# Two-layer encoder with grouped-query attention and a mixture-of-experts feed-forward

A Trainium2 kernel in raw Bass, and a series of changes to it. Each change is traced through the code, then its result is given.

The kernel runs `DEPTH` = 2 layers over 256 tokens, each an attention stage followed by a gather, expert and scatter stage. Every engine has its own program: SP and Pool start most of the DMAs, PE does the matmuls and transposes into the eight banks of `ps`, the Activation engine (ACT) does squares, logarithms, exponentials and copies, and DVE does reductions, norms, softmax scaling and routing. Small per-token values such as `ms`, `rstd`, `hs`, `hm`, `hr` and `rc` are column ranges of the one buffer `stat`. The engines are ordered only by counted semaphores, with wait values computed from counters such as the layer, the head group `g` or the score unit `u`. On DVE the helper `step` makes the engine wait for its own instruction before it goes on.

## The inputs

The reference program's inputs, by name, type and shape:

~~~text
x: float32 [1, 256, 1024]
ln_mix: float32 [2, 1024]
w_qkv: float32 [2, 1024, 1536]
q_norm: float32 [2, 64]
k_norm: float32 [2, 64]
w_o: float32 [2, 1024, 1024]
rel_bias: float32 [16, 32]
sinks: float32 [1, 16]
ln_ffn: float32 [2, 1024]
w_group: float32 [2, 1024, 4]
w_expert: float32 [2, 1024, 16]
w1: float32 [2, 16, 1024, 512]
w3: float32 [2, 16, 1024, 512]
w2: float32 [2, 16, 512, 1024]
~~~

## The kernel

This version passes the check below. Parts that the changes do not touch are left out, as marked.

~~~python
from contextlib import ExitStack
import concourse.bass as bass
import numpy as np
from concourse import mybir
F32 = mybir.dt.float32
I32 = mybir.dt.int32
ALU = mybir.AluOpType
ACT = mybir.ActivationFunctionType
AX = mybir.AxisListType.X
P = 128
D = 1024
SEQ = 256
TT = SEQ // P
KB = D // P
DEPTH = 2
HEADS, KV_HEADS, HD = 16, 4, 64
NQ, NKV = HEADS * HD, KV_HEADS * HD
SCALE = HD ** -0.5
EPS = 1e-6
NEG = -1e30
WINDOW = 128
BUCKETS = 32
GROUPS, PER_GROUP = 4, 4
EXPERTS = GROUPS * PER_GROUP
DE = 512
FB = DE // P
PAIRS = EXPERTS // 2
SLOTS = 32
ROUNDS = P // SLOTS
QUARTERS = 4
UNIT = 4096
LOGITS = GROUPS + EXPERTS
REL = 2 * SEQ
STEPS = 2 * TT
SLICES = 2 * STEPS
DUOS = 2 * SLICES
def shape_constants():
    i = np.arange(P)
    ident = np.eye(P, dtype=np.float32)
    before = (i[:, None] < i[None, :]).astype(np.float32)
    slot = np.broadcast_to(np.arange(SLOTS, dtype=np.float32), (P, SLOTS))
    place_no = slot + np.float32(1.0)
# ... lines 43 to 45 left out
    pos = np.arange(SEQ)
    ang = np.stack([(pos // 64).astype(np.float32)[:, None] * freqs, (pos % 64).astype(np.float32)[:, None] * freqs], 1)
    rope = np.stack([np.cos(ang), np.sin(ang)], 0).astype(np.float32)
    rope = rope.reshape(2, TT, P, 2 * half).transpose(2, 0, 1, 3).reshape(P, -1)
    table = np.concatenate([ident, ident[:, ::-1], before, slot, place_no, group, rope], 1).astype(np.float32)
    rel = np.arange(REL) - (SEQ - 1)
    n = np.abs(rel)
    nb = BUCKETS // 2
    exact = nb // 2
    large = exact + (np.log(np.maximum(n, 1).astype(np.float32) / np.float32(exact))
                     / np.float32(np.log(128 / exact)) * np.float32(nb - exact)).astype(np.int32)
    bucket = np.where(rel > 0, nb, 0) + np.where(n < exact, n, np.minimum(large, nb - 1))
    spread = np.zeros((BUCKETS + 1, REL), np.float32)
    spread[bucket, np.arange(REL)] = 1.0 / SCALE
    spread[BUCKETS, n > WINDOW] = 1.0 / SCALE
    return table, spread
def encoder(nc, x, ln_mix, w_qkv, q_norm, k_norm, w_o, rel_bias, sinks, ln_ffn, w_group, w_expert,
            w1, w3, w2, table, spread, out):
    with ExitStack() as ctx:
        def sb(name, shape, dt=F32):
            return ctx.enter_context(nc.sbuf_tensor(name, shape, dt))
        def sem(name):
            return ctx.enter_context(nc.semaphore(name))
        x_sb = sb("x_sb", [P, TT, D])
        ring = sb("ring", [P, 6, UNIT])
        attw = sb("attw", [P, 5, UNIT])
        work = sb("work", [P, UNIT])
        TABLE = table.shape[1]
        consts = sb("consts", [P, TABLE])
        ones = sb("ones", [P, P])
        ropet = sb("ropet", [P, 2, 2, TT, HD])
        wr = sb("wr", [P, KB, LOGITS])
        gqk = sb("gqk", [P, DEPTH, 2, HD])
        gains = sb("gains", [P, 2 * DEPTH, KB])
        sink = sb("sink", [P, HEADS])
        stat = sb("stat", [P, 119])
        posm = sb("posm", [P, TT, EXPERTS])
        comb = sb("comb", [P, TT, EXPERTS])
        flag = sb("flag", [P, DEPTH], I32)
        ps = ctx.enter_context(nc.psum_tensor("ps", [P, 8, 512], F32))
        bias_dram = nc.dram_tensor("bias_rows", (HEADS, REL), F32, kind="Internal").ap()
        o = 0
        ident, o = consts[:, o:o + P], o + P
        flip, o = consts[:, o:o + P], o + P
        before, o = consts[:, o:o + P], o + P
        slot_no, o = consts[:, o:o + SLOTS], o + SLOTS
        place_no, o = consts[:, o:o + SLOTS], o + SLOTS
        group_no, o = consts[:, o:o + EXPERTS], o + EXPERTS
        rope_raw = consts[:, o:TABLE].rearrange("p (w t a s) -> p w t a s", w=2, t=TT, a=2)
        def w13_view(unit):
            return unit.rearrange("p (e k f) -> p e k f", e=2, k=KB // 2)
        def w2_view(unit):
            return unit.rearrange("p (e k f) -> p e k f", e=2, k=FB // 2)
        def ring_w13(which, kh):
            return w13_view(ring[:, 2 * which + kh, :])
        def ring_w2(kh):
            return w2_view(ring[:, 4 + kh, :])
        wqkv = [attw[:, u, :].rearrange("p (k f) -> p k f", k=KB) for u in range(3)]
        wo = attw[:, 3:5, :].rearrange("p u f -> p (u f)").rearrange("p (b f) -> p b f", b=KB)
        def odd_w13(which, kh):
            return w13_view(attw[:, 2 * which + kh, :])
        def odd_w2(kh):
            return ring_w2(1) if kh else w2_view(attw[:, 4, :])
        vv = attw[:, 0, 0:512].rearrange("p (t c) -> p t c", t=TT)
        kT = attw[:, 0, 512:1024].rearrange("p (a t) -> p a t", a=2)
# ... lines 111 to 116 left out
        oT = work[:, 0:2048].rearrange("p (b t) -> p b t", b=KB)
        t0, t1, t2, sq = (work[:, 2048 + 512 * n:2560 + 512 * n] for n in range(4))
        square_dump = work[:, 2048:3072]
        bias_sb = [ring[:, 5, 512 * b:512 * b + 512].rearrange("p (h k) -> p h k", h=2) for b in range(4)]
# ... lines 121 to 123 left out
        rel_rows = work[0:HEADS, 128:128 + BUCKETS]
        rel_t = posm[0:BUCKETS + 1, 0, :]
        xg = work[:, 0:2048].rearrange("p (k c) -> p k c", k=KB)
        y_sb = work[:, 2048:3072]
        h_sb = work[:, 3072:3584]
        hT = work[:, 3584:4096].rearrange("p (k s) -> p k s", k=FB)
        ropet_flat = ropet.rearrange("p w c t d -> p (w c t d)")
        pg = ropet_flat[:, 0:256].rearrange("p (t e s) -> p t e s", t=TT, e=PER_GROUP)
        pc = ropet_flat[:, 256:384].rearrange("p (t e s) -> p t e s", t=TT, e=2)
        pcT = ropet_flat[:, 384:512]
        rt = [work[:, 2048 + 64 * n:2112 + 64 * n] for n in range(14)]
        top_at = work[:, 3840:3840 + 8 * 2 * TT].bitcast(mybir.dt.uint32)
        ssq, ms, root, rstd, log = stat[:, 0:2], stat[:, 2:4], stat[:, 4:6], stat[:, 6:8], stat[:, 103:105]
        near = stat[:, 105:107]
        ms_r2 = stat[:, 8:10]
        hs_even, hm, hr = (stat[:, 10 + 8 * n:18 + 8 * n] for n in range(3))
        hs_odd, hl, hn = stat[:, 95:103], stat[:, 103:111], stat[:, 111:119]
        q_scale = stat[:, 63:95].rearrange("p (t h) -> p t h", t=TT)
        mx, nb, sm, sd, se, rc, rs = (stat[:, 34 + 4 * n:38 + 4 * n].rearrange("p (b h) -> p b h", b=2) for n in range(7))
        x_landed = [sem(f"x_landed{tt}") for tt in range(TT)]
        table_landed, small_landed = sem("table_landed"), sem("small_landed")
        turn_landed, spread_landed, wr_landed = sem("turn_landed"), sem("spread_landed"), sem("wr_landed")
        wkv_landed = [sem(f"wkv_landed{kh}") for kh in range(2)]
        wq_landed = [sem(f"wq_landed{a}") for a in range(2)]
        wo_landed = sem("wo_landed")
        even_landed = [sem(f"even_landed{u}") for u in range(5)]
        odd_landed = [sem(f"odd_landed{u}") for u in range(5)]
        last_landed = sem("last_landed")
        bias_written, out_written = sem("bias_written"), sem("out_written")
        bias_landed = [sem(f"bias_landed{b}") for b in range(4)]
        consts_set, gains_turned, gains_ready = sem("consts_set"), sem("gains_turned"), sem("gains_ready")
        bias_made, bias_copied, rope_ready = sem("bias_made"), sem("bias_copied"), sem("rope_ready")
        squared, ms_ready, ms_log, root_ready, rstd_ready = (sem("squared"), sem("ms_ready"), sem("ms_log"), sem("root_ready"),
                                                             sem("rstd_ready"))
        xt_done, xt_copied = sem("xt_done"), sem("xt_copied")
        qkv_done, sq_done, hms_ready, hms_log, hroot_ready = (sem("qkv_done"), sem("sq_done"), sem("hms_ready"), sem("hms_log"),
                                                              sem("hroot_ready"))
        qkn_ready, turned, turn_copied = sem("qkn_ready"), sem("turned"), sem("turn_copied")
        scored, max_ready, exp_done, p_ready = sem("scored"), sem("max_ready"), sem("exp_done"), sem("p_ready")
        pt_done, pt_copied, pv_done, o_copied = sem("pt_done"), sem("pt_copied"), sem("pv_done"), sem("o_copied")
        wo_done, attn_added = sem("wo_done"), sem("attn_added")
        logits_done, exp_in, exp_out, sel_ready = sem("logits_done"), sem("exp_in"), sem("exp_out"), sem("sel_ready")
        pos_done, routed, flag_ready = sem("pos_done"), sem("routed"), sem("flag_ready")
        tile_summed = sem("tile_summed")
        seeded, x_scaled = sem("seeded"), sem("x_scaled")
        moe_out_dve, moe_out_act = sem("moe_out_dve"), sem("moe_out_act")
# ... lines 170 to 191 left out
        SMALL = 16 * 5
# ... lines 193 to 196 left out
        def duo_place(u):
            step, b = divmod(u, 4)
            a, tt = divmod(step, 2)
            return tt, 8 * a + 4 * (b % 2) + 2 * (b // 2)
        def more_rounds(eng, L):
            eng.wait_ge(flag_ready, L + 1)
            return eng.value_load(flag[0:1, L:L + 1], min_val=0, max_val=1)
        block = ctx.enter_context(nc.Block())
        @block.sync
        def _(sp):
            def load_wqkv(L, u):
                c = (NQ, 0, 512)[u]
                src = w_qkv[L].rearrange("(k p) f -> p k f", p=P)[:, :, c:c + 512]
                if u == 0:
                    for kh in range(2):
                        sp.dma_start(wqkv[u][:, 4 * kh:4 * kh + 4, :], src[:, 4 * kh:4 * kh + 4, :]).then_inc(wkv_landed[kh], 16)
                else:
                    sp.dma_start(wqkv[u], src).then_inc(wq_landed[u - 1], 16)
            def load_wo(L, a):
                wov = w_o[L].rearrange("(a c j d) f -> c d a j f", a=2, c=2, j=4)
                for c in range(2):
                    sp.dma_start(wo[HD * c:HD * c + HD, 4 * a:4 * a + 4, :], wov[c, :, a]).then_inc(wo_landed, 16)
            def load_unit(L, pair, u, landed, dst=None):
                view = (w1v, w3v, w2v)[u // 2]
                if dst is None:
                    dst = ring_w2(u % 2) if u >= 4 else ring_w13(u // 2, u % 2)
                for e in range(2):
                    sp.dma_start(dst[:, e], view[L, pair, u % 2, e]).then_inc(landed, 16)
            def load_even(L, pair, us):
                for u in us:
                    load_unit(L, pair, u, even_landed[u])
            def load_odd(L, pair, us):
                for u in us:
                    load_unit(L, pair, u, odd_landed[u], odd_w2(0) if u == 4 else odd_w13(u // 2, u % 2))
# ... lines 231 to 233 left out
                def load_last():
                    sp.wait_ge(main.w2_used, 3 * n + 3)
                    load_unit(L, i + 1, 5, last_landed)
# ... lines 237 to 261 left out
            for L in range(DEPTH):
                n = PAIRS * (L + 1)
                sp.wait_ge(qkv_done, 6 * (L + 1))
                load_odd(L, 1, (2,))
                if L:
# ... lines 267 to 305 left out
        def _(pool):
            def load_router(L):
                pool.dma_start(wr[:, :, 0:GROUPS], w_group[L].rearrange("(k p) g -> p k g", p=P)).then_inc(wr_landed, 16)
                pool.dma_start(wr[:, :, GROUPS:LOGITS], w_expert[L].rearrange("(k p) g -> p k g", p=P)).then_inc(wr_landed, 16)
# ... lines 310 to 316 left out
            pool.wait_ge(bias_written, 16)
            pool.wait_ge(qkv_done, 6 * (DEPTH - 1) + 1)
            for u in range(DUOS):
                b = u % 4
# ... lines 321 to 327 left out
        def _(act):
# ... lines 329 to 332 left out
            def square_x(n):
                for tt in range(TT):
                    if n == 0:
                        act.wait_ge(x_landed[tt], 16)
                    elif n % 2:
                        act.wait_ge(attn_added, 4 * (n // 2) + 2 * tt + 2)
                    else:
                        act.wait_ge(moe_out_dve, n)
                        act.wait_ge(moe_out_act, n)
                    if tt:
                        act.wait_ge(squared, TT * n + tt)
                    act.activation(square_dump, x_sb[:, tt, :], ACT.Square,
                                   accum_out=ssq[:, tt:tt + 1]).then_inc(squared, 1)
                act.wait_ge(ms_ready, n + 1)
                act.activation(log, ms, ACT.Ln).then_inc(ms_log, 1)
                act.wait_ge(ms_log, n + 1)
                act.activation(root, log, ACT.Exp, scale=-0.5).then_inc(root_ready, 1)
            for L in range(DEPTH):
                act.preload_act_table_set("natural_log_exp_and_others")
                square_x(2 * L)
                if L == 0:
                    act.wait_ge(bias_made, 1)
                    act.copy(bias_rows, ps[0:HEADS, 3, 0:REL]).then_inc(bias_copied, 1)
                def square_heads(g):
                    w = KV_HEADS * HD if g < 2 else 512
                    act.wait_ge(qkv_done, 6 * L + g + 1)
                    if 6 * L + g:
                        act.wait_ge(hms_ready, 6 * L + g)
                    act.activation(sq[:, 0:w], ps[:, g, 0:w], ACT.Square).then_inc(sq_done, 1)
                def inverse_head_rms(g):
                    nh = KV_HEADS if g < 2 else 8
                    act.wait_ge(hms_ready, 6 * L + g + 1)
                    act.activation(hl[:, 0:nh], hm[:, 0:nh], ACT.Ln).then_inc(hms_log, 1)
                    act.wait_ge(hms_log, 6 * L + g + 1)
                    act.activation(hr[:, 0:nh], hl[:, 0:nh], ACT.Exp, scale=-0.5).then_inc(hroot_ready, 1)
                def copy_k():
                    act.wait_ge(turned, 5 * L + 1)
                    act.copy(kT.rearrange("p a t -> p (a t)"), ps[:, 6, :]).then_inc(turn_copied, 1)
                def copy_q(n):
                    a, tt = divmod(n, 2)
                    act.wait_ge(turned, 5 * L + 2 + n)
                    act.copy(qT[:, a, tt].rearrange("p j q -> p (j q)"),
                             ps[:, (7, 6, 4, 5)[n], :]).then_inc(turn_copied, 1)
                def exps(u):
                    act.wait_ge(max_ready, DUOS * L + u + 1)
                    if u >= 4:
                        act.wait_ge(pt_done, DUOS * L + u - 3)
                    tt, h0 = duo_place(u)
                    for h in range(2):
                        src, scale = ((ps[:, u % 4, 256 * h:256 * h + 256], q_scale[:, tt, h0 + h:h0 + h + 1]) if L == 0 else
                                      (prob[:, u % 4, h, :], 1.0))
                        last = act.activation(prob[:, u % 4, h, :], src, ACT.Exp, bias=nb[:, u % 2, h:h + 1],
                                              scale=scale, accum_out=sm[:, u % 2, h:h + 1])
                    if L == 1:
                        last = act.activation(se[:, u % 2, :], sd[:, u % 2, :], ACT.Exp)
                    last.then_inc(exp_done, 1)
                def copy_probs(u):
                    v, c = divmod(u, 2)
                    act.wait_ge(pt_done, DUOS * L + u + 1)
                    if v >= 2:
                        act.wait_ge(pv_done, SLICES * L + v - 1)
                    act.copy(pT[v % 2][:, c],
                             ps[:, 6, :].rearrange("p (t q) -> p t q", t=TT)).then_inc(pt_copied, 1)
                for g in range(4):
                    if L == 0 and g == 0:
                        act.wait_ge(bias_written, 16)
                    square_heads(g)
# ... lines 400 to 423 left out
                square_x(2 * L + 1)
                act.wait_ge(rstd_ready, 2 * L + 2)
                for tt in range(TT):
                    act.wait_ge(seeded, TT * L + tt + 1)
                    act.activation(x_sb[:, tt, :], x_sb[:, tt, :], ACT.Copy, scale=rstd[:, tt:tt + 1]).then_inc(x_scaled, 1)
                for n in range(2):
                    act.wait_ge(exp_in, 2 * L + n + 1)
                    if n == 0:
                        act.activation(rt[8][:, 0:TT * GROUPS], rt[8][:, 0:TT * GROUPS], ACT.Exp).then_inc(exp_out, 1)
                    else:
                        act.activation(rt[9][:, 0:TT], rt[9][:, 0:TT], ACT.Exp).then_inc(exp_out, 1)
                def moe_pair(m, R, i):
                    n = PAIRS * R + i
# ... lines 437 to 459 left out
        def _(dve):
            steps = [0]
            def step(ins):
                steps[0] += 1
                ins.then_inc(dve_step, 1)
                dve.wait_ge(dve_step, steps[0])
# ... lines 466 to 477 left out
                        for f in range(2):
                            dve.tensor_tensor(ropet[:, w, 0, tt, :].rearrange("p (a f s) -> p a f s", a=2, f=2)[:, :, f, :],
                                              g[:, :, f, :], rope_raw[:, 0, tt], ALU.mult)
                            ins = dve.scalar_tensor_tensor(
                                ropet[:, w, 1, tt, :].rearrange("p (a f s) -> p a f s", a=2, f=2)[:, :, f, :],
                                g[:, :, 1 - f, :], -1.0 if f == 0 else 1.0, rope_raw[:, 1, tt], ALU.mult, ALU.mult)
                ins.then_inc(rope_ready, 1)
                step(dve.tensor_tensor(gqk[:, 1, 1, :], gqk[:, 1, 1, :], gqk[:, 1, 0, :], ALU.mult))
            def mean_square(n):
                dve.wait_ge(squared, TT * (n + 1))
                dve.tensor_scalar(ms, ssq, 1.0 / D, EPS, ALU.mult, ALU.add).then_inc(ms_ready, 1)
            def inverse_rms(n):
                dve.wait_ge(root_ready, n + 1)
                step(dve.scalar_tensor_tensor(near, root, -0.5, root, ALU.mult, ALU.mult))
                step(dve.tensor_tensor(near, near, ms, ALU.mult))
                dve.scalar_tensor_tensor(rstd, near, 1.5, root, ALU.add, ALU.mult).then_inc(rstd_ready, 1)
                dve.wait_ge(rstd_ready, n + 1)
            def copy_xt(n, only=None):
                for tt in range(TT) if only is None else [only]:
                    for kh in range(2):
                        dve.wait_ge(xt_done, 4 * n + 2 * tt + kh + 1)
                        g = gains[:, n // 2 + DEPTH * (n % 2), 4 * kh:4 * kh + 4].unsqueeze(2).broadcast_to([P, 4, P])
                        dve.tensor_tensor(xT[:, 4 * kh:4 * kh + 4, P * tt:P * tt + P],
                                          ps[:, 4 + 2 * tt + kh, :].rearrange("p (k q) -> p k q", k=4), g,
                                          ALU.mult).then_inc(xt_copied, 1)
            def head_norm(L, g):
                tt, part = g % 2, g // 2
                nh = KV_HEADS if part == 0 else 8
                w = nh * HD
                heads = lambda ap: ap[:, 0:w].rearrange("p (h d) -> p h d", h=nh)
                by_j = lambda ap: ap[:, 0:w].rearrange("p (c j d) -> p c j d", j=4, c=2)
                shaped = by_j if part else heads
                raw = ps[:, g, :]
                hs = hs_odd if tt else hs_even
                if part == 0:
                    dst = kn[:, tt, :].rearrange("p (h d) -> p h d", h=nh)
                else:
                    slot = 2 * (part - 1) + tt
                    dst = qn[:, slot % 2, :].rearrange("p (j c d) -> p c j d", j=4, c=2)
                def rotate(src):
                    which = 0 if part else 1
                    C, S = ropet[:, which, 0, tt, :], ropet[:, which, 1, tt, :]
                    dve.tensor_tensor(heads(t1), heads(src), C.unsqueeze(1).broadcast_to([P, nh, HD]), ALU.mult)
                    split = lambda ap: ap[:, 0:w].rearrange("p (h a f s) -> p h a f s", h=nh, a=2, f=2)
                    Sf = S.rearrange("p (a f s) -> p a f s", a=2, f=2)
                    for f in range(2):
                        for a in range(2):
                            ins = dve.tensor_tensor(split(t2)[:, :, a, f, :], split(src)[:, :, a, 1 - f, :],
                                                    Sf[:, a, f, :].unsqueeze(1).broadcast_to([P, nh, HD // 4]), ALU.mult)
                    step(ins)
                    if part and slot >= 2:
                        dve.wait_ge(turned, 5 * L + slot)
                    dve.tensor_tensor(dst, shaped(t1), shaped(t2), ALU.add).then_inc(qkn_ready, 1)
                dve.wait_ge(sq_done, 6 * L + g + 1)
                step(dve.tensor_reduce(hs[:, 0:nh], sq[:, 0:w].rearrange("p (h d) -> p h d", h=nh), AX, ALU.add))
                dve.tensor_scalar(hm[:, 0:nh], hs[:, 0:nh], ms_r2[:, tt:tt + 1], EPS, ALU.mult, ALU.add).then_inc(hms_ready, 1)
                if part and L == 0:
                    rotate(raw)
                dve.wait_ge(hroot_ready, 6 * L + g + 1)
                step(dve.scalar_tensor_tensor(hn[:, 0:nh], hr[:, 0:nh], -0.5, hr[:, 0:nh], ALU.mult, ALU.mult))
                step(dve.tensor_tensor(hn[:, 0:nh], hn[:, 0:nh], hm[:, 0:nh], ALU.mult))
                step(dve.scalar_tensor_tensor(hn[:, 0:nh], hn[:, 0:nh], 1.5, hr[:, 0:nh], ALU.add, ALU.mult))
                if part and L == 0:
                    step(dve.tensor_scalar(q_scale[:, tt, 8 * part - 8:8 * part], hn, rstd[:, tt:tt + 1], SCALE, ALU.mult, ALU.mult))
                    return
                step(dve.tensor_scalar(hs[:, 0:nh], hn[:, 0:nh], rstd[:, tt:tt + 1], None, ALU.mult))
                if part:
                    if slot >= 2:
                        dve.wait_ge(turned, 5 * L + slot)
                    for c in range(2):
                        ins = dve.tensor_tensor(dst[:, c], by_j(raw)[:, c],
                                                hs[:, 4 * c:4 * c + 4].unsqueeze(2).broadcast_to([P, 4, HD]), ALU.mult)
                    ins.then_inc(qkn_ready, 1)
                    return
                step(dve.tensor_tensor(heads(t0), heads(raw), hs[:, 0:nh].unsqueeze(2).broadcast_to([P, nh, HD]), ALU.mult))
                dve.wait_ge(qkv_done, 6 * L + 2)
                dve.tensor_scalar(vv[:, tt, :], ps[:, g, 256:512], rstd[:, tt:tt + 1], None, ALU.mult)
                if L == 0:
                    rotate(t0)
                else:
                    dve.tensor_tensor(dst, heads(t0), gqk[:, L, 1, :].unsqueeze(1).broadcast_to([P, nh, HD]),
                                      ALU.mult).then_inc(qkn_ready, 1)
            def duo_max(L, u):
                bank = ps[:, u % 4, :].rearrange("p (h k) -> p h k", h=2)
                dve.wait_ge(scored, DUOS * L + u + 1)
                if L == 0:
                    step(dve.tensor_reduce(mx[:, u % 2, :], bank, AX, ALU.max))
                    tt, h0 = duo_place(u)
                    dve.scalar_tensor_tensor(nb[:, u % 2, :], mx[:, u % 2, :], -1.0, q_scale[:, tt, h0:h0 + 2],
                                             ALU.mult, ALU.mult).then_inc(max_ready, 1)
                    return
                s, b = divmod(u, 4)
                tt, h0 = duo_place(u)
# ... lines 571 to 573 left out
                for h in range(2):
                    ins = dve.tensor_tensor_reduce(prob[:, b, h, :], bank[:, h, :], bias_sb[b][:, h, :], SCALE,
                                                   sink[:, h0 + h:h0 + h + 1], ALU.add, ALU.max, mx[:, u % 2, h:h + 1])
                step(ins)
                step(dve.tensor_tensor(sd[:, u % 2, :], sink[:, h0:h0 + 2], mx[:, u % 2, :], ALU.subtract))
                dve.tensor_scalar(nb[:, u % 2, :], mx[:, u % 2, :], -1.0, None, ALU.mult).then_inc(max_ready, 1)
            def duo_scale(L, u):
                dve.wait_ge(exp_done, DUOS * L + u + 1)
                total = sm[:, u % 2, :]
                if L == 1:
                    step(dve.tensor_tensor(rs[:, u % 2, :], total, se[:, u % 2, :], ALU.add))
                    total = rs[:, u % 2, :]
                step(dve.reciprocal(rc[:, u % 2, :], total))
                for h in range(2):
                    ins = dve.tensor_scalar(prob[:, u % 4, h, :], prob[:, u % 4, h, :], rc[:, u % 2, h:h + 1], None, ALU.mult)
                ins.then_inc(p_ready, 1)
                dve.wait_ge(p_ready, DUOS * L + u + 1)
            def copy_o(L, s):
                a, tt = divmod(s, 2)
                dve.wait_ge(pv_done, SLICES * L + 2 * s + 2)
                if s == 0:
                    dve.wait_ge(qkv_done, 6 * (L + 1))
                dve.tensor_copy(oT[:, 4 * a:4 * a + 4, P * tt:P * tt + P],
                                ps[:, 7, :].rearrange("p (j q) -> p j q", j=4)).then_inc(o_copied, 1)
            E = EXPERTS
# ... lines 599 to 631 left out
            def weigh_choice_in(L):
                dve.tensor_tensor(eg, lg8[:, :, 0:GROUPS], top_g[:, :, 0:1].broadcast_to([P, TT, GROUPS]), ALU.subtract)
                dve.tensor_tensor(e12.unsqueeze(2), top_e[:, :, 1:2], top_e[:, :, 0:1], ALU.subtract)
                step(dve.tensor_tensor(oh2, sel, oh1, ALU.subtract))
                step(dve.tensor_tensor(eg, eg, rstd.unsqueeze(2).broadcast_to([P, TT, GROUPS]), ALU.mult))
                dve.tensor_tensor(e12, e12, rstd, ALU.mult).then_inc(exp_in, 2)
                dve.wait_ge(exp_in, 2 * L + 2)
            def place(L):
                dve.wait_ge(pos_done, L + 1)
                step(dve.scalar_tensor_tensor(posm[:, :, 0:E], ps[:, 4, 64:64 + TT * E].rearrange("p (t w) -> p t w", t=TT),
                                              1.0, sel, ALU.add, ALU.mult))
                build_gather(main, 0)
                step(dve.tensor_reduce(sum_g[:, 0:1], ps[:, 4, 64 + TT * E:64 + 2 * TT * E], AX, ALU.max))
                dve.tensor_scalar(flag[:, L:L + 1], sum_g[:, 0:1], float(SLOTS), None, ALU.is_gt).then_inc(flag_ready, 1)
                dve.wait_ge(flag_ready, L + 1)
            def weigh_choice(L):
                dve.wait_ge(exp_out, 2 * L + 2)
                dve.tensor_scalar(second_w, e12, 1.0, None, ALU.add)
                step(dve.tensor_reduce(sum_g, eg, AX, ALU.add))
                step(dve.tensor_tensor(sum_g, sum_g, second_w, ALU.mult))
                step(dve.reciprocal(first_w, sum_g))
                step(dve.tensor_tensor(second_w, first_w, e12, ALU.mult))
                dve.tensor_tensor(oh1, oh1, first_w.unsqueeze(2).broadcast_to([P, TT, E]), ALU.mult)
                step(dve.tensor_tensor(oh2, oh2, second_w.unsqueeze(2).broadcast_to([P, TT, E]), ALU.mult))
                step(dve.tensor_tensor(comb[:, :, :], oh1[:, :, :], oh2[:, :, :], ALU.add))
            def experts(t, n, count):
                return t[:, :, n:n + count] if isinstance(n, int) else t[:, :, bass.ds(n, count)]
            def spread_over(t, n, count):
                return experts(t, n, count).unsqueeze(3).broadcast_to([P, TT, count, SLOTS])
            def build_gather(m, group):
                places = place_no.unsqueeze(1).unsqueeze(1).broadcast_to([P, TT, PER_GROUP, SLOTS])
                dve.tensor_tensor(pg, places, spread_over(posm, PER_GROUP * group, PER_GROUP),
                                  ALU.is_equal).then_inc(m.pg_built, 1)
            def build_combine(m, pair, j):
                dve.tensor_tensor(pc, pg[:, :, 2 * j:2 * j + 2, :], spread_over(comb, 2 * pair, 2),
                                  ALU.mult).then_inc(m.pc_built, 1)
            def copy_gathered(L, m, G, q, bank):
                dve.wait_ge(m.gathered, QUARTERS * G + q + 1)
                g = gains[:, L + DEPTH, 2 * q:2 * q + 2].unsqueeze(2).broadcast_to([P, 2, 2 * P])
                dve.tensor_tensor(xg[:, 2 * q:2 * q + 2, :], ps[:, bank, :].rearrange("p (k c) -> p k c", k=2), g,
                                  ALU.mult).then_inc(m.xg_copied, 1)
            def moe_pair(L, m, R, i, group, j, first=False, last=False):
                n = PAIRS * R + i
                G = GROUPS * R + group
# ... lines 676 to 678 left out
                build_combine(m, i, j)
                if j and not last:
                    dve.wait_ge(m.pc_built, n + 1)
                    build_gather(m, group + 1)
                dve.wait_ge(m.silu_done, n + 1)
                dve.wait_ge(m.w13_used, 4 * n + 4)
                dve.tensor_tensor(h_sb, h_sb, ps[:, 7, :], ALU.mult).then_inc(m.h_ready, 1)
                if j and not last:
                    copy_gathered(L, m, G + 1, 0, 7)
                    copy_gathered(L, m, G + 1, 1, 6)
# ... lines 689 to 694 left out
                ins.then_inc(m.y0_copied, 1)
                if j and not last:
                    copy_gathered(L, m, G + 1, 3, 7)
            def first_group(L, m, R):
                for q, bank in enumerate(first_banks):
                    copy_gathered(L, m, GROUPS * R, q, bank)
            def moe_round(L, m, R, first):
                moe_pair(L, m, R, 0, 0, 0, first=first)
                with dve.Fori(0, GROUPS - 1) as g:
                    moe_pair(L, m, R, 2 * g + 1, g, 1)
                    moe_pair(L, m, R, 2 * g + 2, g + 1, 0)
                moe_pair(L, m, R, PAIRS - 1, GROUPS - 1, 1, last=True)
            for L in range(DEPTH):
# ... lines 708 to 710 left out
                inverse_rms(2 * L)
                step(dve.scalar_tensor_tensor(ms_r2, rstd, 1.0 / HD, rstd, ALU.mult, ALU.mult))
                if L == 0:
                    make_rotary_tables()
                for g in range(4):
                    head_norm(L, g)
                duo_max(L, 0)
                for u in range(1, DUOS):
                    duo_max(L, u)
                    duo_scale(L, u - 1)
                    if u == 2:
                        head_norm(L, 4)
                    if u == 7:
                        head_norm(L, 5)
                    if u % 4 == 3 and u >= 7:
                        copy_o(L, u // 4 - 1)
                duo_scale(L, DUOS - 1)
                for n in range(4):
                    tt, half = divmod(n, 2)
                    dve.wait_ge(wo_done, 4 * L + n + 1)
                    xs = x_sb[:, tt, 512 * half:512 * half + 512]
                    dve.tensor_tensor(xs, xs, ps[:, (4, 5, 2, 3)[n], :], ALU.add).then_inc(attn_added, 1)
                    if n == 1:
                        copy_o(L, STEPS - 1)
                    if n == 3:
# ... lines 736 to 745 left out
                with dve.If(more_rounds(dve, L) > 0):
                    m = extra[L]
                    dve.wait_ge(main.scattered, PAIRS * (L + 1))
                    with dve.Fori(0, ROUNDS - 1) as r:
                        dve.tensor_scalar(posm[:, :, :], posm[:, :, :], -float(SLOTS), None, ALU.add).then_inc(m.pg_built, 1)
                        dve.wait_ge(m.pg_built, (GROUPS + 1) * r + 1)
                        build_gather(m, 0)
# ... lines 753 to 759 left out
        def _(pe):
            def turn_x(n, only=None):
                for tt in range(TT) if only is None else [only]:
                    if n == 0:
                        pe.wait_ge(x_landed[tt], 16)
# ... lines 765 to 781 left out
            for L in range(DEPTH):
# ... lines 783 to 789 left out
                def qkv(g, ks=range(KB)):
                    part, tt = divmod(g, 2)
                    if ks[0] == 0:
                        pe.wait_ge(xt_copied, 8 * L + 2 * tt + 2)
                        if L == 0 and g == 3:
                            pe.wait_ge(bias_copied, 1)
                        if part:
                            pe.wait_ge(wq_landed[part - 1], 16 * (L + 1))
                    for k in ks:
                        if part == 0 and k % 4 == 0:
# ... lines 800 to 802 left out
                    if ks[-1] == KB - 1:
                        last.then_inc(qkv_done, 1)
                def turn_k():
                    pe.wait_ge(qkn_ready, 6 * L + 2)
                    pe.wait_ge(xt_copied, 8 * L + 4)
                    for a in range(2):
                        for t in range(TT):
                            last = pe.transpose(ps[:, 6, 256 * a + P * t:256 * a + P * t + P],
                                                kn[:, t, P * a:P * a + P], ident)
                    last.then_inc(turned, 1)
                def turn_q(n):
                    pe.wait_ge(qkn_ready, 6 * L + 3 + n)
                    if n == 1:
                        pe.wait_ge(turn_copied, 5 * L + 1)
                    for j in range(4):
                        last = pe.transpose(ps[:, (7, 6, 4, 5)[n], P * j:P * j + P], qn[:, n % 2, P * j:P * j + P], order)
                    last.then_inc(turned, 1)
                def scores(v):
                    step, jj = divmod(v, 2)
                    a, tt = divmod(step, 2)
                    if v < 2:
                        pe.wait_ge(qkn_ready, 6 * L + 2 + 2 * v)
                    else:
                        pe.wait_ge(exp_done if L == 0 else max_ready, DUOS * L + 2 * v - 2)
# ... lines 827 to 836 left out
                def turn_probs(u):
                    pe.wait_ge(p_ready, DUOS * L + u + 1)
                    if u:
                        pe.wait_ge(pt_copied, DUOS * L + u)
                    else:
                        pe.wait_ge(turn_copied, 5 * L + 3)
                    for t in range(TT):
                        for h in range(2):
                            q0 = 256 * t + P * h
                            last = pe.transpose(ps[:, 6, q0:q0 + P], prob[:, u % 4, h, P * t:P * t + P], order)
                    last.then_inc(pt_done, 1)
# ... lines 848 to 926 left out
                def seed(tt):
                    for half in range(2):
                        last = pe.matmul(ps[:, 2 * tt + half, :], ident, x_sb[:, tt, 512 * half:512 * half + 512], start=True, stop=True)
                    last.then_inc(seeded, 1)
# ... lines 931 to 941 left out
                E = EXPERTS
# ... lines 943 to 945 left out
                def gather(m, q, bank):
                    room = ps[:, bank, :].rearrange("p (k e t s) -> p k e t s", k=2, e=PER_GROUP, t=TT)
                    for k in range(2):
                        c = (2 * q + k) * P
                        for tt in range(TT):
                            last = pe.matmul(room[:, k, :, tt, :], x_sb[:, tt, c:c + P],
                                             pg[:, tt].rearrange("p e s -> p (e s)"), start=True, stop=True)
                    last.then_inc(m.gathered, 1)
                def scatter(m, n, final=False):
                    pe.wait_ge(m.y0_copied, n)
                    pe.wait_ge(m.y1_copied, n)
                    for half in range(2):
                        for tt in range(TT):
                            rows = slice(2 * SLOTS * tt, 2 * SLOTS * tt + 2 * SLOTS)
                            last = pe.matmul(ps[:, 2 * tt + half, :], pcT[rows, :], y_sb[rows, 512 * half:512 * half + 512],
                                             start=False, stop=False, skip_group_check=True, tile_position=(2 * SLOTS * tt, 0))
                            if final and half and tt == 0:
                                last.then_inc(tile_summed, 1)
                    last.then_inc(m.scattered, 1)
                def moe_pair(m, R, i, group, j, built, landed, w13=ring_w13, w2=ring_w2, first=False, last_pair=False):
                    n = PAIRS * R + i
                    G = GROUPS * R + group
# ... lines 968 to 996 left out
                    def down(kh, half):
                        for k in range(2 * kh, 2 * kh + 2):
                            for e in range(2):
                                last = pe.matmul(ps[64 * e:64 * e + 64, 4 + half, :],
                                                 hT[:, k, 64 * e:64 * e + 64],
                                                 w2(kh)[:, e, k % 2, 512 * half:512 * half + 512],
                                                 start=(k == 0), stop=(k == FB - 1), tile_position=(0, 64 * e))
                        return last
# ... lines 1005 to 1018 left out
                def first_group(m, L):
                    for q, bank in enumerate(first_banks):
                        if q == QUARTERS - 1:
                            pe.wait_ge(flag_ready, L + 1)
                        gather(m, q, bank)
                def moe_round(m, R, built, even_has, odd_has, odd_w13, odd_w2):
                    moe_pair(m, R, 0, 0, 0, built, even_has(0, 0), first=True)
                    with pe.Fori(0, GROUPS - 1) as g:
                        moe_pair(m, R, 2 * g + 1, g, 1, g + built, odd_has(2 * g + 1, g), odd_w13, odd_w2)
                        moe_pair(m, R, 2 * g + 2, g + 1, 0, g + built + 1, even_has(2 * g + 2, g + 1))
                    moe_pair(m, R, PAIRS - 1, GROUPS - 1, 1, built + GROUPS - 1, odd_has(PAIRS - 1, GROUPS - 1), odd_w13, odd_w2,
                             last_pair=True)
# ... lines 1031 to 1034 left out
                def even_has(i, half_i):
                    return lambda u: pe.wait_ge(*((even_landed[u], 32 * half_i + 32 * (PAIRS // 2 * L + 1)) if u < 5 else
                                                  (last_landed, 32 * i + 32 * (b0 + 1))))
                def odd_has(i, half_i):
                    return lambda u: pe.wait_ge(*((odd_landed[u], 32 * half_i + 32 * (PAIRS // 2 * L + 1)) if u < 5 else
                                                  (last_landed, 32 * i + 32 * (b0 + 1))))
                moe_round(main, L, GROUPS * L + 1, even_has, odd_has, odd_w13, odd_w2)
# ... lines 1042 to 1045 left out
            def rounds_of(L):
                m = extra[L]
                pe.transpose(ps[:, 7, 0:P], ident, ident).then_inc(m.w2_used, 1)
                with pe.Fori(0, ROUNDS - 1) as r:
                    has = lambda i, half_i: (lambda u: pe.wait_ge(extra_landed[L], 192 * PAIRS * r + 192 * i + 192))
                    built = (GROUPS + 1) * r + 2
                    pe.wait_ge(m.pg_built, built)
                    first_group(m, L)
                    moe_round(m, r, built, has, has, ring_w13, ring_w2)
                    scatter(m, PAIRS * r + PAIRS)
# ... lines 1056 to 1061 left out
_INS = ["x", "ln_mix", "w_qkv", "q_norm", "k_norm", "w_o", "rel_bias", "sinks", "ln_ffn", "w_group", "w_expert",
        "w1", "w3", "w2"]
def kernel(**inputs):
# ... lines 1065 to 1069 left out
    for name, a in [(n, np.ascontiguousarray(inputs[n])) for n in _INS] + [("table", table), ("spread", spread)]:
        arrays[f"in_{name}_dram"] = a
        args.append(nc.dram_tensor(f"in_{name}_dram", a.shape, mybir.dt.from_np(a.dtype), kind="ExternalInput").ap())
    out = nc.dram_tensor("out_dram", (1, SEQ, D), F32, kind="ExternalOutput").ap()
# ... lines 1074 to 1077 left out
~~~

## The check

Each version is built for the chip and then run in the instruction-level simulator with its race detector on. The run must end, and the outputs must be finite and agree with the reference within bounds. A version can fail by a data race (a PSUM bank conflict among them), a semaphore race, a deadlock, NaN or inf, wrong values, a read of memory that it has not written, or a refusal by the build. The simulator fills memory that was never written with NaN and refuses most reads of bytes that still belong to an earlier tile.

## Change 1, to the kernel above

~~~diff
--- before.py
+++ after.py
@@ -344,9 +344,9 @@
                     act.activation(square_dump, x_sb[:, tt, :], ACT.Square,
                                    accum_out=ssq[:, tt:tt + 1]).then_inc(squared, 1)
                 act.wait_ge(ms_ready, n + 1)
-                act.activation(log, ms, ACT.Ln).then_inc(ms_log, 1)
+                act.activation(ms, ms, ACT.Ln).then_inc(ms_log, 1)
                 act.wait_ge(ms_log, n + 1)
-                act.activation(root, log, ACT.Exp, scale=-0.5).then_inc(root_ready, 1)
+                act.activation(rstd, ms, ACT.Exp, scale=-0.5).then_inc(rstd_ready, 1)
             for L in range(DEPTH):
                 act.preload_act_table_set("natural_log_exp_and_others")
                 square_x(2 * L)
@@ -487,10 +487,6 @@
                 dve.wait_ge(squared, TT * (n + 1))
                 dve.tensor_scalar(ms, ssq, 1.0 / D, EPS, ALU.mult, ALU.add).then_inc(ms_ready, 1)
             def inverse_rms(n):
-                dve.wait_ge(root_ready, n + 1)
-                step(dve.scalar_tensor_tensor(near, root, -0.5, root, ALU.mult, ALU.mult))
-                step(dve.tensor_tensor(near, near, ms, ALU.mult))
-                dve.scalar_tensor_tensor(rstd, near, 1.5, root, ALU.add, ALU.mult).then_inc(rstd_ready, 1)
                 dve.wait_ge(rstd_ready, n + 1)
             def copy_xt(n, only=None):
                 for tt in range(TT) if only is None else [only]:
~~~

The change drops the DVE correction of the inverse RMS: the Activation engine takes the logarithm in place in `ms`, writes `rstd` itself and increments `rstd_ready`. Two things are to be checked: whether every reader of the previous `rstd` has finished before the `ACT.Exp` overwrites it, and whether `rstd` without the correction is accurate enough for routing and the outputs.

`act.activation(rstd, ms, ACT.Exp, scale=-0.5).then_inc(rstd_ready, 1)` runs once per `square_x` call, so `rstd_ready` still reaches n + 1 for `inverse_rms(n)` and 2 * L + 2 for the scaling of `x_sb`. Before the writes with n = 1 and n = 3, `square_x` waits for `attn_added` 4 and 8. DVE adds those counts after `head_norm(L, 5)`, whose read of `rstd` a `step` closes; the earlier reads, the product into `vv` included, stand before that step on the same queue. Before n = 2, ACT has waited for `exp_in` 2, added by the `e12` multiply that reads `rstd`; the `eg` multiply ahead of it is stepped. ACT's own `ACT.Copy` reads add `x_scaled`, for which PE waits before the expert matmuls that add `w13_used`; ACT waits for `w13_used` in `moe_pair`, before the next layer's `square_x`. `mean_square(n + 1)` rewrites `ms` after squares that ACT queues behind the `ACT.Exp`.

The dropped lines were one Newton step, leaving about 1.5e² of a relative error e. The skill's page "ScalarE: Activation LUTs" puts exp at 187 ULP over [-10, 10], about 2e-5, and an error of the logarithm enters halved. `weigh_choice_in` subtracts `top_g` first and multiplies by `rstd` afterwards, so this factor does not reorder a token's logits.

Verdict: it passes the check.

Result: the version passed the check.

## Change 2, on top of change 1

This one passes the check and is taken as given; a later change starts from it.

~~~diff
--- before.py
+++ after.py
@@ -78,7 +78,7 @@
         gqk = sb("gqk", [P, DEPTH, 2, HD])
         gains = sb("gains", [P, 2 * DEPTH, KB])
         sink = sb("sink", [P, HEADS])
-        stat = sb("stat", [P, 119])
+        stat = sb("stat", [P, 103])
         posm = sb("posm", [P, TT, EXPERTS])
         comb = sb("comb", [P, TT, EXPERTS])
         flag = sb("flag", [P, DEPTH], I32)
@@ -133,11 +133,10 @@
         pcT = ropet_flat[:, 384:512]
         rt = [work[:, 2048 + 64 * n:2112 + 64 * n] for n in range(14)]
         top_at = work[:, 3840:3840 + 8 * 2 * TT].bitcast(mybir.dt.uint32)
-        ssq, ms, root, rstd, log = stat[:, 0:2], stat[:, 2:4], stat[:, 4:6], stat[:, 6:8], stat[:, 103:105]
-        near = stat[:, 105:107]
+        ssq, ms, rstd = stat[:, 0:2], stat[:, 2:4], stat[:, 6:8]
         ms_r2 = stat[:, 8:10]
         hs_even, hm, hr = (stat[:, 10 + 8 * n:18 + 8 * n] for n in range(3))
-        hs_odd, hl, hn = stat[:, 95:103], stat[:, 103:111], stat[:, 111:119]
+        hs_odd = stat[:, 95:103]
         q_scale = stat[:, 63:95].rearrange("p (t h) -> p t h", t=TT)
         mx, nb, sm, sd, se, rc, rs = (stat[:, 34 + 4 * n:38 + 4 * n].rearrange("p (b h) -> p b h", b=2) for n in range(7))
         x_landed = [sem(f"x_landed{tt}") for tt in range(TT)]
@@ -153,8 +152,7 @@
         bias_landed = [sem(f"bias_landed{b}") for b in range(4)]
         consts_set, gains_turned, gains_ready = sem("consts_set"), sem("gains_turned"), sem("gains_ready")
         bias_made, bias_copied, rope_ready = sem("bias_made"), sem("bias_copied"), sem("rope_ready")
-        squared, ms_ready, ms_log, root_ready, rstd_ready = (sem("squared"), sem("ms_ready"), sem("ms_log"), sem("root_ready"),
-                                                             sem("rstd_ready"))
+        squared, ms_ready, ms_log, rstd_ready = sem("squared"), sem("ms_ready"), sem("ms_log"), sem("rstd_ready")
         xt_done, xt_copied = sem("xt_done"), sem("xt_copied")
         qkv_done, sq_done, hms_ready, hms_log, hroot_ready = (sem("qkv_done"), sem("sq_done"), sem("hms_ready"), sem("hms_log"),
                                                               sem("hroot_ready"))
@@ -362,9 +360,9 @@
                 def inverse_head_rms(g):
                     nh = KV_HEADS if g < 2 else 8
                     act.wait_ge(hms_ready, 6 * L + g + 1)
-                    act.activation(hl[:, 0:nh], hm[:, 0:nh], ACT.Ln).then_inc(hms_log, 1)
+                    act.activation(hm[:, 0:nh], hm[:, 0:nh], ACT.Ln).then_inc(hms_log, 1)
                     act.wait_ge(hms_log, 6 * L + g + 1)
-                    act.activation(hr[:, 0:nh], hl[:, 0:nh], ACT.Exp, scale=-0.5).then_inc(hroot_ready, 1)
+                    act.activation(hr[:, 0:nh], hm[:, 0:nh], ACT.Exp, scale=-0.5).then_inc(hroot_ready, 1)
                 def copy_k():
                     act.wait_ge(turned, 5 * L + 1)
                     act.copy(kT.rearrange("p a t -> p (a t)"), ps[:, 6, :]).then_inc(turn_copied, 1)
@@ -530,13 +528,10 @@
                 if part and L == 0:
                     rotate(raw)
                 dve.wait_ge(hroot_ready, 6 * L + g + 1)
-                step(dve.scalar_tensor_tensor(hn[:, 0:nh], hr[:, 0:nh], -0.5, hr[:, 0:nh], ALU.mult, ALU.mult))
-                step(dve.tensor_tensor(hn[:, 0:nh], hn[:, 0:nh], hm[:, 0:nh], ALU.mult))
-                step(dve.scalar_tensor_tensor(hn[:, 0:nh], hn[:, 0:nh], 1.5, hr[:, 0:nh], ALU.add, ALU.mult))
                 if part and L == 0:
-                    step(dve.tensor_scalar(q_scale[:, tt, 8 * part - 8:8 * part], hn, rstd[:, tt:tt + 1], SCALE, ALU.mult, ALU.mult))
+                    step(dve.tensor_scalar(q_scale[:, tt, 8 * part - 8:8 * part], hr, rstd[:, tt:tt + 1], SCALE, ALU.mult, ALU.mult))
                     return
-                step(dve.tensor_scalar(hs[:, 0:nh], hn[:, 0:nh], rstd[:, tt:tt + 1], None, ALU.mult))
+                step(dve.tensor_scalar(hs[:, 0:nh], hr[:, 0:nh], rstd[:, tt:tt + 1], None, ALU.mult))
                 if part:
                     if slot >= 2:
                         dve.wait_ge(turned, 5 * L + slot)
~~~

## Change 3, on top of change 2

~~~diff
--- before.py
+++ after.py
@@ -78,7 +78,7 @@
         gqk = sb("gqk", [P, DEPTH, 2, HD])
         gains = sb("gains", [P, 2 * DEPTH, KB])
         sink = sb("sink", [P, HEADS])
-        stat = sb("stat", [P, 103])
+        stat = sb("stat", [P, 95])
         posm = sb("posm", [P, TT, EXPERTS])
         comb = sb("comb", [P, TT, EXPERTS])
         flag = sb("flag", [P, DEPTH], I32)
@@ -135,8 +135,7 @@
         top_at = work[:, 3840:3840 + 8 * 2 * TT].bitcast(mybir.dt.uint32)
         ssq, ms, rstd = stat[:, 0:2], stat[:, 2:4], stat[:, 6:8]
         ms_r2 = stat[:, 8:10]
-        hs_even, hm, hr = (stat[:, 10 + 8 * n:18 + 8 * n] for n in range(3))
-        hs_odd = stat[:, 95:103]
+        hs, hm, hr = (stat[:, 10 + 8 * n:18 + 8 * n] for n in range(3))
         q_scale = stat[:, 63:95].rearrange("p (t h) -> p t h", t=TT)
         mx, nb, sm, sd, se, rc, rs = (stat[:, 34 + 4 * n:38 + 4 * n].rearrange("p (b h) -> p b h", b=2) for n in range(7))
         x_landed = [sem(f"x_landed{tt}") for tt in range(TT)]
@@ -502,7 +501,6 @@
                 by_j = lambda ap: ap[:, 0:w].rearrange("p (c j d) -> p c j d", j=4, c=2)
                 shaped = by_j if part else heads
                 raw = ps[:, g, :]
-                hs = hs_odd if tt else hs_even
                 if part == 0:
                     dst = kn[:, tt, :].rearrange("p (h d) -> p h d", h=nh)
                 else:
~~~

The change replaces `hs_even` and `hs_odd` with a single `hs` used by every `head_norm` call and shrinks `stat` to 95 columns. Two things are to be checked: whether every remaining view of `stat`, `q_scale` included, lies within 95 columns, and whether the last reads of `hs` in one call are complete before the `tensor_reduce` of the next call writes it.

The views of `stat` are `ssq`, `ms`, `rstd` and `ms_r2` below column 10, then `hs` 10 to 17, `hm` 18 to 25, `hr` 26 to 33, seven views up to 61, and `q_scale` 63 to 94. All lie within 95 columns, so this place holds.

For key groups the last read of `hs` is the product into `t0`, inside `step`. For query groups with L = 0 it is the `tensor_scalar` into `hm`; DVE then waits for `hroot_ready`, which ACT adds only after that instruction's `hms_ready`. With L = 1 and g = 2 the last reads are the two multiplies by `hs[:, 4 * c:4 * c + 4]`. Only the second carries an increment, on `qkn_ready`, and DVE does not wait for it.

`head_norm(1, 3)` follows directly. Its wait for `sq_done` 10 proves nothing about the multiplies: `square_heads(3)` needs `hms_ready` 9, which was added before them. DVE's last wait on itself is the `step` that wrote `hs`. The `tensor_reduce` therefore writes columns 10 to 17 with the first multiply's read of 10 to 13 still unordered, a data race on `stat`.

Verdict: it fails with a data race.

Result: the version failed with a data race.

~~~text
RaceCondition: Single-core race (core 0)
WRITE(stat) without proper synchronization with prior op READ(stat) which is DVE instruction #304, but this WRITE is only synchronized with DVE instructions through #303.
Prior Instruction I-1861 : DVE TensorTensor wait:S[dve_step]>=82 out=[dt.float32@attw_set+1024:[[20480, 128], [128, 4], [1, 64]]] in=[dt.float32@ps_set+1024:[[4096, 128], [1, 256]], dt.float32@stat_set+10:[[95, 128], [1, 4], [0, 64]]] op=AluOpType.mult 
Current Instruction I-1864 : DVE TensorReduce wait:S[sq_done]>=10 out=[dt.float32@stat_set+10:[[95, 128], [1, 8]]] in=[dt.float32@work_set+3584:[[4096, 128], [64, 8], [1, 64]]] op=AluOpType.add axis=AxisListType.X  update:S[dve_step]++1
~~~

## Change 4, to the kernel above

~~~diff
--- before.py
+++ after.py
@@ -362,9 +362,9 @@
                 def inverse_head_rms(g):
                     nh = KV_HEADS if g < 2 else 8
                     act.wait_ge(hms_ready, 6 * L + g + 1)
-                    act.activation(hl[:, 0:nh], hm[:, 0:nh], ACT.Ln).then_inc(hms_log, 1)
+                    act.activation(hm[:, 0:nh], hm[:, 0:nh], ACT.Ln).then_inc(hms_log, 1)
                     act.wait_ge(hms_log, 6 * L + g + 1)
-                    act.activation(hr[:, 0:nh], hl[:, 0:nh], ACT.Exp, scale=-0.5).then_inc(hroot_ready, 1)
+                    act.activation(hr[:, 0:nh], hm[:, 0:nh], ACT.Exp, scale=-0.5).then_inc(hroot_ready, 1)
                 def copy_k():
                     act.wait_ge(turned, 5 * L + 1)
                     act.copy(kT.rearrange("p a t -> p (a t)"), ps[:, 6, :]).then_inc(turn_copied, 1)
~~~

The change makes `inverse_head_rms` write the logarithm over `hm` and read it back from there, in place of `hl`. Two things are to be checked: whether the Activation engine's read of `hm` in `ACT.Exp` is complete before DVE writes `hm` for the next head group, and whether `hm` holds the value that the correction of `hn` in `head_norm` needs when it reads it.

`act.activation(hr[:, 0:nh], hm[:, 0:nh], ACT.Exp, scale=-0.5)` adds to `hroot_ready`, and `head_norm` waits for 6 * L + g + 1 before it goes on. The next group's `tensor_scalar` into `hm` stands behind that wait on DVE, so ACT's read is complete by then. Inside ACT the wait on `hms_log` puts `ACT.Exp` after `ACT.Ln`. The order holds at this place.

The correction computes -0.5 * `hr` * `hr`, multiplies it by `hm`, adds 1.5 and multiplies by `hr`. With m the mean square that DVE wrote, `hr` squared is 1/m, so the factor should be 1.5 - 0.5 = 1. DVE reads `hm` after `hroot_ready`, and by then the in-place `ACT.Ln` has replaced m by ln m.

The factor becomes 1.5 - 0.5 * ln(m) / m. For m = 1 it is 1.5; since ln(m) / m never exceeds 1/e, it is nowhere below 1.316, and it changes with m. It enters `q_scale` for the queries of layer 0 and `hs` for the keys and the queries of layer 1, so every query-key product grows in size at least 1.73 times, unevenly, and the softmax weights and the output are wrong.

Verdict: it gives wrong values.

Result: the version gave wrong values.

~~~text
output 0 (1, 256, 1024): relative error 4.278e-01 (under 2e-2 is asked for); farthest at (0, 65, 693): -12.083627700805664 for 14.733290672302246
~~~
